# A change to a kernel

A Trainium2 kernel in raw Bass. Each change is traced through the code before it is run; then its result is given, and at the end why.

## The inputs

From the reference program:

~~~python
D_MODEL = 1024
BATCH = 1
SEQ = 1024
DEPTH = 2
N_MIXERS = 2
EXPAND = 2
D_INNER = EXPAND * D_MODEL
HEAD_SIZE = 64
N_HEADS = D_INNER // HEAD_SIZE
LORA_DECAY = 64
LORA_A = 64
LORA_V = 32
N_LERP = 6
CONV_WIDTH = 3
N_RWKV = (DEPTH + 1) // 2
N_CONV = DEPTH // 2
RMS_EPS = 1e-6
GN_EPS = 64e-5
L2_EPS = 1e-12
DEPTH_2 = 1
D_MIX = D_MODEL
ATT_HEADS = 8
ATT_HEAD_DIM = 64
ATT_WIDTH = ATT_HEADS * ATT_HEAD_DIM
KV_LATENT = 128
IDX_HEADS = 8
IDX_DIM = 32
TOPK_MAX = 256
Q_BLOCK = 128
SSM_WIDTH = D_MIX - ATT_WIDTH
GROUP_CH = 16
N_GROUPS = SSM_WIDTH // GROUP_CH
STATE = 64
DT_MIN = 0.001
DT_MAX = 0.1
LN_EPS = 1e-5
DEEPNORM_ALPHA = (2 * DEPTH_2) ** 0.25
DEEPNORM_BETA = (8 * DEPTH_2) ** -0.25
SPLITS = (ATT_WIDTH, KV_LATENT, IDX_HEADS * IDX_DIM, IDX_DIM, IDX_HEADS, ATT_WIDTH, SSM_WIDTH, SSM_WIDTH)
D_IN = sum(SPLITS)
_drawn_inputs = setup_inputs
def setup_inputs(seed=0):
    out = dict(first_inputs(seed))
    for name, value in second_inputs(seed + 1).items():
        if name != "x":
            out[name + "_2"] = value
    return out
def setup_inputs(seed=0):
    import zlib
    import numpy as np
    out = dict(_drawn_inputs(seed))
    spreads = {}
    factors = {'a_w1': 4.399,
     'a_w2': 4.371,
     'a_lnw': 4.951,
     'a_lnb': 4.961,
     'b_norm': 2.926,
     'final_norm': 2.872,
     'kv_norm_g_2': 8.0,
     'w_uk_2': 3.329,
     'w_uv_2': 2.762,
     'log_dt_2': 64.0,
     'a_re_2': 64.0,
     'a_im_2': 64.0,
     'b_re_2': 64.0,
     'b_im_2': 64.0,
     'c_re_2': 64.0,
     'c_im_2': 64.0,
     'b_glu_2': 64.0,
     'ln_b_2': 5.699}
    for name, (base, spread) in spreads.items():
        noise = np.random.default_rng([zlib.crc32(name.encode()), seed]).standard_normal(out[name].shape)
        drawn = base * np.exp(spread * noise) if base else spread * noise
        out[name] = __import__('jax').numpy.asarray(drawn.astype(out[name].dtype))
    for name, factor in factors.items():
        out[name] = (out[name] * factor).astype(out[name].dtype)
    return out
~~~

## The kernel

This version passes the check below. Parts that the changes do not touch are left out, as marked.

~~~python
import math
from contextlib import ExitStack
import concourse.bass as bass
from concourse import mybir
F32 = mybir.dt.float32
F32R = mybir.dt.float32r
ACT = mybir.ActivationFunctionType
ALU = mybir.AluOpType
P = 128
SEQ = 1024
D = 1024
DI = 2048
ND = D // P
NF = DI // P
HEAD = 64
HALF = 512
NHALF = SEQ // HALF
CH = 64
NCH = 4
PASS = NCH * CH
NPASS = HALF // PASS
CONV = 3
LORA = 64
RMS_EPS = 1e-6
GN_EPS = 64e-5
# ... lines 26 to 35 left out
        self.nc.all_engine_barrier()
def build_constants(nc, sb, block, s, scratch, base):
    k = dict(base)
# ... lines 39 to 45 stand in the diff
    def _(pool):
        count = [0]
        def step(ins):
            count[0] += 1
            ins.then_inc(s["const_step"], 1)
            pool.wait_ge(s["const_step"], count[0])
        def select(t, compare, base, pattern, mult, fill, blocks=None):
# ... lines 53 to 63 left out
        def by_head(name, src):
            for hd in range(2):
                r = slice(hd * HEAD, (hd + 1) * HEAD)
                step(nc.gpsimd.tensor_copy(k[name][r, :], src[r, r]))
# ... lines 68 to 70 left out
        step(nc.gpsimd.tensor_tensor(work[:, :], k["ident"][:, :], work[:, :], ALU.add))
# ... lines 72 to 81 left out
        by_head("neg16l", work)
        step(nc.gpsimd.tensor_tensor(work[:, :], k["b16"][:, :], k["b32"][:, :], ALU.subtract))
        select(work, ALU.is_ge, -1, [[-1, P]], 1, 0.0)
        by_head("neg32l", work)
        step(nc.gpsimd.tensor_tensor(work[:, :], k["b32"][:, :], k["b64"][:, :], ALU.subtract))
# ... lines 87 to 93 stand in the diff
def rwkv_block(nc, d, x1t, base):
    with ExitStack() as ctx:
        def sb(name, shape, dt=F32):
            return ctx.enter_context(nc.sbuf_tensor("a_" + name, shape, dt))
        s = Semaphores(nc, "a_")
        bank = [ctx.enter_context(nc.psum_tensor(f"a_bank{i}", [P, HALF], F32)) for i in range(8)]
# ... lines 100 to 109 left out
        yT = sb("yT", [P, NF, HALF])
        wt = sb("wt", [P, 4, ND, P])
        wo = [wt[:, 2 * i:2 * i + 2, :, :].rearrange("p a b c -> p (a b) c") for i in range(2)]
# ... lines 113 to 119 stand in the diff
            pair[i]["AR"] = sb(f"p{i}_AR", [P, NCH, 2, CH])
            pair[i]["pc"] = sb(f"p{i}_pc", [P, NVEC])
        trs = sb("trs", [P, 4, NCH, CH])
        tr = {n: trs[:, i, :, :] for i, n in enumerate("ABVK")}
        xtok = sb("xtok", [P, PASS // P, D])
        sc = {n: sb("sc_" + n, [P, NCH, CH]) for n in ("Arb", "Aak", "Ark", "M32", "M64")}
        iv1, iv2, pr12 = (sb(n, [P, 2, NCH, CH]) for n in ("iv_1", "iv_2", "pr_12"))
        iv = {"S1": iv1[:, 0, :, :], "E1": iv1[:, 1, :, :], "S2": iv2[:, 0, :, :], "E2": iv2[:, 1, :, :], "X": sb("iv_X", [P, NCH, CH])}
# ... lines 128 to 134 stand in the diff
        lwa1 = sb("lwa1", [P, ND, 2 * LORA])
        lwa1m = sb("lwa1m", [P, ND, 2 * LORA])
        ends = sb("ends", [P, 4, HALF])
        rows1 = ends[:, 0, 0:P]
        rows2 = ends[:, 0, P:2 * P]
        osb = [ends[:, i, :] for i in range(2)]
# ... lines 141 to 147 left out
        with nc.Block() as block:
            k = build_constants(nc, sb, block, s, [ends[:, 1, i * P:(i + 1) * P] for i in range(4)], base)
            @block.sync
            def _(sp):
                for i, n in enumerate(VEC):
                    src = d[n][0] if n != "a_rk" else d[n][0].rearrange("h n -> (h n)")
                    sp.dma_start(rows1[i * NF:(i + 1) * NF, :], src.rearrange("(r c) -> r c", c=P)).then_inc(s["rows"], 16)
                sp.dma_start(rows2[0:ND, :], d["a_norm"][0].rearrange("(r c) -> r c", c=P)).then_inc(s["rows"], 16)
                sp.dma_start(rows2[ND:7 * ND, :], d["a_mu"][0].rearrange("j (r c) -> (j r) c", c=P)).then_inc(s["rows"], 16)
# ... lines 157 to 159 left out
            def _(pe):
                pe.wait_ge(s["rows"], 16 * (len(VEC) + 2))
                pe.wait_ge(s["const"], 1)
                nv, nd = len(VEC) * NF, 7 * ND
                nc.tensor.transpose(bank[0][:, 0:nv], rows1[0:nv, :], k["ident"][0:nv, 0:nv]).then_inc(s["pg"], 1)
# ... lines 165 to 175 stand in the diff
                nc.vector.memset(S4[:, 2, :], 0.0).then_inc(s["bv"], 1)
                nc.vector.memset(S4[:, 3, :], 0.0).then_inc(s["xT"], 1)
                nc.vector.memset(S4[:, 4, :], 0.0).then_inc(s["bdR"], 1)
# ... lines 179 to 184 left out
                for cols, j in ((w_rows, 1), (a_rows, 4)):
                    nc.vector.tensor_tensor(lwa1m[:, :, cols], lwa1[:, :, cols], dcols[:, 1 + j, :].unsqueeze(2).to_broadcast([P, ND, LORA]), ALU.mult)
# ... lines 187 to 189 left out
            @block.scalar
            def _(act):
# ... lines 192 to 197 stand in the diff
                with eng.Fori(0, NPASS) as q:
                    ps = h * NPASS + q
                    before(ps, h)
                    first(ps * NF, 0, 0, ps)
                    step(ps * NF, 0, 0, q, ps * NF + 1)
                    with eng.Fori(0, NF // 2 - 1) as kk:
# ... lines 204 to 208 left out
        with nc.Block() as block:
# ... lines 210 to 239 left out
            def _(pe):
                mm, ident = nc.tensor.matmul, k["ident"]
                def before(ps, h):
# ... lines 243 to 254 left out
                    for c in range(ND):
                        pe.wait_ge(s["xx"], ps * ND + c + 1)
                        h_c, first, last = hT[:, c, 1:PASS + 1], c == 0, c == ND - 1
# ... lines 258 to 263 left out
                def at_tiles():
                    pe.wait_ge(s["const"], 1)
                def columns_of(o, src, col):
                    for c in range(NCH):
                        for rows in HEADS:
                            r = mm(o[rows, c:c + 1], src[rows, c * CH:(c + 1) * CH], col[rows, 0:1], start=True, stop=True)
                    return r
                def rows_of(o, col):
                    for c in range(NCH):
                        for rows in HEADS:
                            r = mm(o[rows, c * CH:(c + 1) * CH], col[rows, c:c + 1].to_broadcast([HEAD, CH]), ident[rows, rows], start=True, stop=True)
                    return r
                def by_head(o, lhs, src):
                    for rows in HEADS:
                        r = mm(o[rows, :], lhs[rows, 0:HEAD], src[rows, :], start=True, stop=True)
                    return r
# ... lines 280 to 299 left out
                def gate(m, lo, hi):
                    if lo == 0:
                        pe.wait_ge(s["wg"], (m + 1) * 16)
                        pe.wait_ge(s["gs"], m + 1)
# ... lines 304 to 306 left out
                def vals(m, lo, hi, bk=1):
                    if lo == 0:
                        pe.wait_ge(s["wv"], (m + 1) * 16)
                        if bk == 1:
                            pe.wait_ge(s["k2"], m + 1)
# ... lines 312 to 314 left out
                def key_norm(m):
                    there = pe.compute_val(m + 1)
                    at_tiles()
                    pe.wait_ge(s["ksq"], there)
                    columns_of(bank[6], t["ksq"], base["ones"]).then_inc(s["pss"], 1)
                def key_norm_out(m):
                    there = pe.compute_val(m + 1)
                    at_tiles()
                    pe.wait_ge(s["rn"], there)
                    rows_of(bank[6], col4["rinv"]).then_inc(s["prinv"], 1)
                def bonus_sum(m, e):
                    there = pe.compute_val(m + 1)
# ... lines 327 to 347 stand in the diff
                    gate(m, 0, ND)
                    receptance(m, 0, ND)
# ... lines 350 to 352 left out
                def step(n, par, p, q, m, p_before=None):
                    bdt, e2 = pair[par], pair[1 - par]
                    ready = pe.compute_val(n + 1)
                    def quad(bk, lhs, rhs, wide=CH, at=0):
                        for c in range(NCH):
# ... lines 358 to 367 stand in the diff
                            what(m, lo, hi)
                    A, R = bdt["AR"][:, :, 0, :], bdt["AR"][:, :, 1, :]
                    V = bdt["v"][:, :].rearrange("p (c n) -> p c n", n=CH)
                    AR = bdt["AR"][:, :, :, :].rearrange("p c w t -> p c (w t)")
                    two = pe.compute_val(n + 2)
                    at_tiles()
                    pe.wait_ge(s["bd"], two)
                    quad(3, bdt["B"], AR, 2 * CH).then_inc(s["N"], 1)
                    quad(4, A, bdt["B"]).then_inc(s["Mm"], 1)
                    two = pe.compute_val(n + 2)
                    at_tiles()
                    pe.wait_ge(s["bonus_out"], two)
                    quad(5, bdt["K"], AR, 2 * CH).then_inc(s["Aak"], 1)
                    chained = pe.compute_val(n * NCH + 1)
                    at_tiles()
                    pe.wait_ge(s["Sc"], chained)
# ... lines 384 to 391 stand in the diff
                    fill(keys, 0, 2)
# ... lines 393 to 446 stand in the diff
                    if m is not None:
                        key_norm_out(m)
                        at_tiles()
                        pe.wait_ge(s["Ark_out"], ready)
                        bonus_sum(m, e2)
# ... lines 452 to 462 stand in the diff
                    fill(vals, 2, 5)
                    def heads(bk, at, c, lhs, rhs, start, stop):
                        for rows in HEADS:
                            r = mm(bank[bk][rows, at + c * CH:at + (c + 1) * CH], lhs[rows, c, :], rhs[rows, c, :], start=start, stop=stop)
                        return r
                    at_tiles()
                    pe.wait_ge(s["P12"], ready)
                    quad(3, pr["P1"], tr["B"]).then_inc(s["pG"], 1)
                    if m is not None:
                        unit = pe.compute_val(m + 2)
                        at_tiles()
                        pe.wait_ge(s["bd"], unit)
# ... lines 475 to 482 left out
                    quad(5, pr["P1"], sc["Arb"]).then_inc(s["pR"], 1)
                    fill(vals, 5, ND)
                    if m is not None:
                        gated = pe.compute_val(m + 2)
                        at_tiles()
                        pe.wait_ge(s["gs"], gated)
                    at_tiles()
                    pe.wait_ge(s["G"], ready)
                    for c in range(NCH):
                        if c:
                            states = pe.compute_val(n * NCH + c + 1)
# ... lines 494 to 510 stand in the diff
                            n = h * ND + j * 2 + i
                            pe.wait_ge(s["dve_pass"], (h + 1) * NPASS + 1)
                            pe.wait_ge(s[f"wo{i}"], 16 * (h * (ND // 2) + j) + 16)
                            pe.wait_ge(s["osb"], n + 1)
                            for c in range(NF):
                                mm(bank[i][:, :], wo[i][:, c, :], yT[:, c, :], start=(c == 0), stop=False)
# ... lines 517 to 522 left out
            def _(act):
                a = nc.scalar.activation
                def before(ps, h):
                    act.wait_ge(s["dve_pass"], ps + 1)
                    for i in range(2):
                        act.wait_ge(s[f"x1t{i}"], 16 * (h * (ND // 2)) + 16)
                    for c in range(ND):
# ... lines 530 to 533 left out
                        a(sqt[c % 2][:, :], bank[c][:, 0:PASS], ACT.Square).then_inc(s["sq"], 1)
                    act.wait_ge(s["msq"], ps + 1)
                    a(t["var"][:, :], t["var"][:, :], ACT.Sqrt).then_inc(s["rms"], 1)
# ... lines 537 to 550 left out
                def keys(m, e):
                    act.wait_ge(s["pk"], m + 1)
                    a(t["ksq"][:, :], bank[1][:, 0:PASS], ACT.Square, scale=e["pc"][:, KK:KK + 1]).then_inc(s["ksq"], 1)
                    a(t["kk"][:, :], bank[1][:, 0:PASS], ACT.Copy, scale=e["pc"][:, KK:KK + 1]).then_inc(s["kr"], 1)
                def vals(m, e, bk=1):
                    act.wait_ge(s["pv"], m + 2)
                    act.wait_ge(s["bv"], m + 1)
                    a(e["v"][:, :], bank[bk][:, 0:PASS], ACT.Copy).then_inc(s["vcp"], 1)
                def bonus(m, e):
                    act.wait_ge(s["pbon"], m + 1)
                    a(e["bon"][:, :], bank[5][:, 0:PASS], ACT.Copy).then_inc(s["bonus_out"], 1)
                def gate(m, e):
                    act.wait_ge(s["pg"], m + 2)
                    act.wait_ge(s["tail"], m + 1)
                    a(e["gs"][:, :], bank[2][:, 0:PASS], ACT.Tanh, scale=0.5).then_inc(s["tg"], 1)
                def first(m, par, p, ps):
# ... lines 567 to 573 left out
                def step(n, par, p, q, m, p_before=None):
                    e = pair[1 - par]
                    def copy(tile, bk, done, scale=1.0):
# ... lines 577 to 592 stand in the diff
                    copy_two(iv2, 2, "S2E2")
                    act.wait_ge(s["pE4"], ready)
                    act.wait_ge(s["X1"], ready)
                    copy_two(iv1, 7, "S4E4")
                    if m is not None:
                        decays(m, e)
                    act.wait_ge(s["pE8"], ready)
                    copy(iv["E2"], 2, "E8")
                    if m is not None:
                        keys(m, e)
                    act.wait_ge(s["pZY"], 2 * n + 1)
# ... lines 604 to 611 stand in the diff
                        bonus(m, e)
                        gate(m, e)
                    act.wait_ge(s["pP12"], ready)
                    copy_two(pr12, 4, "P12", scale=-1.0)
# ... lines 616 to 624 stand in the diff
                            n = h * ND + j * 2 + i
                            act.wait_ge(s["dve_pass"], (h + 1) * NPASS + 1)
                            act.wait_ge(s["xres"], 16 * h + 16)
                            act.wait_ge(s["pout"], n + 1)
                            a(resid[i].rearrange("p (b n) -> p b n", n=P), xres[:, :, bass.ds((j * 2 + i) * P, P)], ACT.Copy).then_inc(s["resid"], 1)
                        for i in range(2):
                            n = h * ND + j * 2 + i
                            act.wait_ge(s["osb"], n + 3)
                            nc.scalar.dma_start(x1t[bass.ds((j * 2 + i) * P, P), bass.ds(h * HALF, HALF)], osb[i]).then_inc(s[f"x1t{i}"], 16)
# ... lines 634 to 637 left out
            def _(pool):
# ... lines 639 to 643 left out
                def before(ps, h):
                    for c in range(ND):
# ... lines 646 to 650 left out
                        if c:
                            pool.wait_ge(s["xx"], n)
                        else:
# ... lines 654 to 660 stand in the diff
                        root(n - 1)
                    if m is not None:
                        bonus(m, pair[1 - par])
                    else:
                        root(n)
                loops(pool, before, lambda m, par, p, ps: bonus(m, pair[par]), step, lambda h: None)
            @block.vector
            def _(v):
                tt, ts, stt = nc.vector.tensor_tensor, nc.vector.tensor_scalar, nc.vector.scalar_tensor_tensor
                def before(ps, h):
                    v.wait_ge(s["dve_pass"], ps + 1)
                    v.wait_ge(s["sq_used"], (ps + 1) * ND)
                    v.wait_ge(s["sq"], (ps + 1) * ND)
                    ts(t["var"][:, :], bank[0][:, 0:PASS], 1.0 / D, RMS_EPS, ALU.mult, ALU.add).then_inc(s["msq"], 1)
                    v.wait_ge(s["rms"], ps + 1)
                    nc.vector.reciprocal(t["var"][:, :], t["var"][:, :]).then_inc(s["rs"], 1)
# ... lines 677 to 699 left out
                    nc.vector.tensor_tensor_scan(t["Ls"][:, :], k["chunk_keep"][:, :], t["sg"][:, :], 0.0, ALU.mult, ALU.add).then_inc(s["Ls"], 1)
# ... lines 701 to 722 left out
                def bonus_keys(m, e):
                    v.wait_ge(s["prk"], m + 2)
                    stt(e["bon"][:, :], bank[0][:, 0:PASS], e["pc"][:, RK:RK + 1], t["k2"][:, :], ALU.mult, ALU.mult).then_inc(s["rkp"], 1)
                    side_by_side(e, 1, bank[0][:, 0:PASS], e["eL"]).then_inc(s["bdR"], 1)
                def clamp(m):
                    v.wait_ge(s["pss"], m + 1)
                    ts(col4["ss"][:, :], bank[6][:, 0:NCH], L2_EPS * L2_EPS, None, ALU.max).then_inc(s["ssm"], 1)
                    v.wait_ge(s["ssm"], m + 1)
                    nc.vector.reciprocal(col4["rinv"][:, :], col4["ss"][:, :]).then_inc(s["rn"], 1)
                def unit_keys(m, e):
                    v.wait_ge(s["prinv"], m + 1)
                    v.wait_ge(s["kan"], m + 1)
                    tt(e["B"][:, :, :].rearrange("p c n -> p (c n)"), bank[6][:, 0:PASS], t["as"][:, :], ALU.mult).then_inc(s["bd"], 1)
                def gate(m, e):
                    v.wait_ge(s["tg"], m + 1)
                    ts(e["gs"][:, :], e["gs"][:, :], 0.5, 0.5, ALU.mult, ALU.add).then_inc(s["sgg"], 1)
                    v.wait_ge(s["sgg"], m + 1)
                    tt(e["gs"][:, :], bank[2][:, 0:PASS], e["gs"][:, :], ALU.mult).then_inc(s["gs"], 1)
                def first(m, par, p, ps):
# ... lines 742 to 748 left out
                    gate(m, e)
                def step(n, par, p, q, m, p_before=None):
# ... lines 751 to 765 stand in the diff
                        v.wait_ge(s["ybv"], n + 1)
                        v.wait_ge(s["gs"], n + 2)
                        o = yT[:, bass.ds(p, 1), bass.ds(q * PASS, PASS)].rearrange("p o n -> p (o n)")
                        tt(o, t["yn"][:, :], e["gs"][:, :], ALU.mult).then_inc(s["tail"], 1)
                    def four(bk):
                        return bank[bk][:, 0:PASS].rearrange("p (c n) -> p c n", n=CH)
                    def same(mask):
                        return k[mask][:, :].unsqueeze(1).to_broadcast([P, NCH, CH])
                    def masked(tile, bk, mask):
                        return tt(tile[:, :, :], four(bk), same(mask), ALU.mult)
                    def add_to_x(after, psum_ready, x_ready):
                        v.wait_ge(s[psum_ready], ready)
                        v.wait_ge(s[x_ready], ready)
                        x = iv["X"][:, :, :].rearrange("p a b -> p (a b)")
                        tt(x, bank[3][:, 0:PASS], x, ALU.add).then_inc(s[after], 1)
                    def masked_heads(tile, bk, w, mask):
                        src = bank[bk][:, :].rearrange("p (c w t) -> p c w t", c=NCH, w=2)
                        return tt(tile[:, :, :], src[:, :, w, :], same(mask), ALU.mult)
                    v.wait_ge(s["N"], ready)
# ... lines 785 to 790 stand in the diff
                    masked(sc["M32"], 4, "neg32l")
                    masked(sc["M64"], 4, "neg64l").then_inc(s["M64"], 1)
                    v.wait_ge(s["Aak"], ready)
# ... lines 794 to 800 stand in the diff
                    if m is not None:
                        rates(m, e2)
                    add_to_x("X4", "pX4", "X2")
                    if p_before is not None:
                        tail(n - 1, e2, p_before)
                    add_to_x("X8", "pX8", "X4")
# ... lines 807 to 809 left out
                    v.wait_ge(s["Sc"], n * NCH + 1)
                    v.wait_ge(s["py"], n + 1)
                    ts(S4[:, 0, :], S_all[:, bass.ds(p, 1), :].rearrange("p o n -> p (o n)"), 1.0, None, ALU.mult).then_inc(s["Sload"], 1)
# ... lines 813 to 819 stand in the diff
                    def ends():
                        return e["eL"][:, CH - 1:PASS:CH].unsqueeze(2).to_broadcast([P, NCH, CH])
                    v.wait_ge(s["pG"], ready)
                    v.wait_ge(s["Sload"], ready)
                    tt(pr["G"][:, :, :], same("diag"), four(3), ALU.add).then_inc(s["G"], 1)
                    v.wait_ge(s["pH"], ready)
                    tt(pr["H"][:, :, :], four(6), ends(), ALU.mult).then_inc(s["H"], 1)
                    v.wait_ge(s["pR"], ready)
                    tt(e["AR"][:, :, 1, :], e["AR"][:, :, 1, :], four(5), ALU.add).then_inc(s["R"], 1)
                    v.wait_ge(s["H"], ready)
                    for c in range(NCH):
                        v.wait_ge(s["pS"], n * NCH + c + 1)
                        stt(S4[:, c + 1, :], bank[7][:, c * CH:(c + 1) * CH], e["eL"][:, (c + 1) * CH - 1:(c + 1) * CH], pr["H"][:, c, :], ALU.mult, ALU.add).then_inc(s["Sc"], 1)
                    v.wait_ge(s["Sc"], (n + 1) * NCH + 1)
# ... lines 834 to 839 stand in the diff
                def after(h):
                    with v.Fori(0, ND // 2) as j:
                        for i in range(2):
# ... lines 843 to 845 left out
                            nc.vector.tensor_copy(osb[i], bank[i][:, :]).then_inc(s["osb"], 1)
                loops(v, before, first, step, after)
        s.give_back()
def conv_block(nc, d, x1t, xT, base):
    with ExitStack() as ctx:
        def sb(name, shape, dt=F32):
            return ctx.enter_context(nc.sbuf_tensor("b_" + name, shape, dt))
        s = Semaphores(nc, "b_")
        bank = [ctx.enter_context(nc.psum_tensor(f"b_bank{i}", [P, HALF], F32)) for i in range(6)]
        wide = ctx.enter_context(nc.psum_tensor("b_wide", [P, SEQ], F32))
# ... lines 856 to 867 left out
        rows = sb("rows", [P, P])
        cols = sb("cols", [P, 2 * ND + CONV * NF])
# ... lines 870 to 881 left out
        def low(eng, l, x, rounded):
# ... lines 883 to 904 left out
        with nc.Block() as block:
# ... lines 906 to 927 left out
                nc.tensor.transpose(bank[0][:, 0:nrow], rows[0:nrow, :], base["ident"][0:nrow, 0:nrow]).then_inc(s["cols"], 1)
                for i in range(4):
                    nc.tensor.transpose(bank[4][:, 0:nrow], rows[0:nrow, :], base["ident"][0:nrow, 0:nrow]).then_inc(s[f"p{i}"], 1)
                nc.tensor.transpose(bank[4][:, 0:nrow], rows[0:nrow, :], base["ident"][0:nrow, 0:nrow]).then_inc(s["pout"], 2)
# ... lines 932 to 1013 left out
            def _(v):
# ... lines 1015 to 1023 left out
                def normed(h, c):
                    n = h * ND + c
                    if n >= 2:
                        v.wait_ge(s["hL"], n - 1)
                    stt(ht[c % 2][:, :], xT[:, c, tokens(h)], cols[:, c:c + 1], rs[:, tokens(h)], ALU.mult, ALU.mult).then_inc(s["ht"], 1)
# ... lines 1029 to 1101 left out
GRP, STATES, GCH = 32, 64, 16
# ... lines 1103 to 1107 left out
IH, IDIM = 8, 32
# ... lines 1109 to 1127 left out
def s5_block(nc, d, xT, base, mixed, latent, gate_a):
    w_in = d["w_in_2"][0].rearrange("(k q) n -> q k n", q=P)
    with ExitStack() as outer:
        y2 = outer.enter_context(nc.sbuf_tensor("s_y2", [P, SUB, SSM], F32))
        with ExitStack() as ctx:
            def sb(name, shape, dt=F32):
                return ctx.enter_context(nc.sbuf_tensor("s_" + name, shape, dt))
# ... lines 1135 to 1149 left out
            wide = sub.enter_context(nc.psum_tensor("s_wide", [P, 2 * HALF], F32))
# ... lines 1151 to 1159 left out
            dg = sp1("dg", [GCH, GRP])
# ... lines 1161 to 1193 left out
                            m = nc.tensor.transpose(bank[2 + i][:, b * P:(b + 1) * P], t[:, b, :], base["ident"][:, :])
                        m.then_inc(s["cT"], 1)
                    pe.wait_ge(s["ldd"], 16)
                    nc.tensor.transpose(bank[4][0:GCH, 0:GRP], dr[:, :], base["ident"][0:GRP, 0:GRP]).then_inc(s["dT"], 1)
                    pe.wait_ge(s["pw"], 1)
                    for i in range(NK):
                        m = nc.tensor.transpose(wide[:, i * GRP:(i + 1) * GRP], pw[:, i, :], base["ident"][0:GRP, 0:GRP])
# ... lines 1201 to 1322 left out
                            m = nc.tensor.transpose(turned[:, g * P:(g + 1) * P], u4[:, g, :, :].rearrange("p i c -> p (i c)"), base["ident"][:, :])
# ... lines 1324 to 1326 left out
                            m = nc.tensor.transpose(turned_b[:, g * P:(g + 1) * P], stb[:, g, :, :].rearrange("p i c -> p (i c)"), base["ident"][:, :])
# ... lines 1328 to 1427 left out
        with ExitStack() as ctx:
            def sb(name, shape, dt=F32):
                return ctx.enter_context(nc.sbuf_tensor("g_" + name, shape, dt))
            s = Semaphores(nc, "g_")
            bank = [ctx.enter_context(nc.psum_tensor(f"g_bank{i}", [P, SEQ], F32)) for i in range(4)]
            NE = SSM // P
# ... lines 1434 to 1436 left out
            rows = sb("rows", [2 * NE, P])
# ... lines 1438 to 1441 left out
            sg = sb("sg", [P, SEQ])
# ... lines 1443 to 1458 left out
                    nc.tensor.transpose(bank[3][:, 0:2 * NE], rows[:, :], base["ident"][0:2 * NE, 0:2 * NE]).then_inc(s["bT"], 1)
# ... lines 1460 to 1464 left out
                            m = nc.tensor.transpose(bank[j % 2][:, e * P:(e + 1) * P], y2[:, j, e * P:(e + 1) * P], base["ident"][:, :])
# ... lines 1466 to 1534 left out
def attention_block(nc, d, xT, base, mixed, latent, gaT):
    with ExitStack() as ctx:
        def sb(name, shape, dt=F32):
            return ctx.enter_context(nc.sbuf_tensor("t_" + name, shape, dt))
# ... lines 1539 to 1550 left out
        with ExitStack() as sub:
# ... lines 1552 to 1557 left out
            sg = sb2("sg", [P, SEQ])
# ... lines 1559 to 1571 left out
                        m = nc.tensor.transpose(big[1][:, b * P:(b + 1) * P], latent[:, 3, b * P:(b + 1) * P], base["ident"][:, :])
# ... lines 1573 to 1575 left out
                        m = nc.tensor.transpose(po[1][:, h * P:(h + 1) * P], wuk[:, 2 * h:2 * h + 2, :].rearrange("p a b -> p (a b)"), base["ident"][:, :])
# ... lines 1577 to 1594 left out
                        m = nc.tensor.transpose(tp[:, b * P:(b + 1) * P], cT[:, b * P:(b + 1) * P], base["ident"][:, :])
# ... lines 1596 to 1630 left out
        with ExitStack() as sub:
# ... lines 1632 to 1650 left out
            with nc.Block() as block:
                @block.tensor
                def _(pe):
# ... lines 1654 to 1660 left out
                    def index(k):
                        b, h = divmod(k, IH)
                        pe.wait_ge(s["pT"], k + 1)
                        rows = slice((h % 4) * IDIM, (h % 4 + 1) * IDIM)
# ... lines 1665 to 1667 left out
                    def turn(k):
                        pe.wait_ge(s["exp"], k + 1)
                        if k:
                            pe.wait_ge(s["pT"], k)
                            pe.wait_ge(s["rl"], min(k, ISLOTS))
                        for j in range(k // AH + 1):
                            m = nc.tensor.transpose(tp[:, j * P:(j + 1) * P], sm[k % 2][:, j * P:(j + 1) * P], base["ident"][:, :])
                        m.then_inc(s["tr"], 1)
# ... lines 1676 to 1693 left out
                            m = nc.tensor.transpose(po[1][:, j * P:(j + 1) * P], att[:, j * P:(j + 1) * P], base["ident"][:, :])
# ... lines 1695 to 1780 left out
                def _(v):
# ... lines 1782 to 1797 left out
                    def choose(b, h):
                        sc = score[b % 2][:, 0:keys(b)]
# ... lines 1800 to 1833 left out
        def sb(name, shape, dt=F32):
            return ctx.enter_context(nc.sbuf_tensor("o_" + name, shape, dt))
        s = Semaphores(nc, "o_")
        bank = [ctx.enter_context(nc.psum_tensor(f"o_bank{i}", [P, D], F32)) for i in range(2)]
# ... lines 1838 to 1933 left out
~~~

## The check

Each version is built for the chip and then run in the instruction-level simulator with its race detector on. The run must end, and the outputs must be finite and agree with the reference within bounds. A version can fail by a data race, a semaphore race, a deadlock, NaN or inf, wrong values, a read of memory that it has not written, or a refusal by the build. The simulator fills memory that was never written with NaN and refuses most reads of bytes that still belong to an earlier tile.

## Change 1, to the kernel above

~~~diff
--- before.py
+++ after.py
@@ -39,7 +39,6 @@
     per_head = ("diag", "center", "upper_incl", "upper", "neg16u", "neg16l", "neg32l", "neg64l")
     k.update((n, sb("const_" + n, [P, CH], F32)) for n in per_head)
     k["minus_half"] = sb("const_minus_half", [P, 1], F32)
-    k["mean_col"] = sb("const_mean_col", [P, 1], F32)
     k.update((n, scratch[i]) for i, n in enumerate(("b16", "b32", "b64", "work")))
     k["chunk_keep"] = sb("const_chunk_keep", [P, PASS], F32)
     @block.gpsimd
@@ -87,7 +86,6 @@
         select(work, ALU.is_ge, -1, [[-1, P]], 1, 0.0)
         by_head("neg64l", work)
         step(nc.gpsimd.memset(k["minus_half"][:, :], -0.5))
-        step(nc.gpsimd.memset(k["mean_col"][:, :], 1.0 / HEAD))
         step(nc.gpsimd.memset(k["chunk_keep"][:, :], 1.0))
         nc.gpsimd.memset(k["chunk_keep"][:, 0:PASS:CH], 0.0).then_inc(s["const"], 1)
     return k
@@ -113,7 +111,7 @@
         lwa2 = sb("lwa2", [2 * LORA, 2, P])
         hwa = sb("hwa", [2 * LORA, PASS])
         w_rows, a_rows = slice(0, LORA), slice(LORA, 2 * LORA)
-        t = {n: sb("t_" + n, [P, PASS]) for n in ("sg", "Ls", "eN", "eLp", "as", "ksq", "kk", "k2", "y", "ysq", "var", "yn", "yc")}
+        t = {n: sb("t_" + n, [P, PASS]) for n in ("sg", "Ls", "eN", "eLp", "as", "ksq", "kk", "k2", "y", "ysq", "var", "yn")}
         pair = [{n: sb(f"p{i}_{n}", [P, PASS]) for n in ("eL", "v", "bon", "gs")} for i in range(2)]
         for i in range(2):
             pair[i].update((n, sb(f"p{i}_{n}", [P, NCH, CH])) for n in "BK")
@@ -128,7 +126,8 @@
         iv["Z"], iv["Y"] = iv["S1"], iv["E1"]
         pr = {n: sb("pr_" + n, [P, NCH, CH]) for n in ("W0", "G", "H")}
         pr["P1"], pr["P2"] = pr12[:, 0, :, :], pr12[:, 1, :, :]
-        col4 = {n: sb("c4_" + n, [P, NCH]) for n in ("var", "rstd", "ss", "rinv")}
+        col4 = {n: sb("c4_" + n, [P, NCH]) for n in ("sum", "var", "rstd", "ss", "rinv")}
+        dg = sb("dg", [P, NCH, CH])
         ln = sb("ln", [P, 2])
         S4 = sb("S4", [P, NCH + 1, CH])
         S_all = sb("S_all", [P, NF, CH])
@@ -165,11 +164,13 @@
                 nc.tensor.transpose(bank[1][:, 0:nd], rows2[0:nd, :], k["ident"][0:nd, 0:nd]).then_inc(s["pout"], 2)
             @block.vector
             def _(v):
-                first = [("x1t0", 16), ("x1t1", 16), ("osb", 2), ("bd", 1), ("gs", 1), ("Yout", 1), ("dve_pass", 1), ("tail", 2), ("Sc", 1), ("py", 1)]
+                first = [("x1t0", 16), ("x1t1", 16), ("osb", 2), ("bd", 1), ("gs", 1), ("Yout", 1), ("dve_pass", 1), ("tail", 2), ("Sc", 1), ("py", 1), ("prs", 1), ("var", 1)]
                 first = [(s[name], count) for name, count in first]
                 for i, (sem, count) in enumerate(first):
                     nc.vector.memset(iv["X"][:, 0, i:i + 1], 0.0).then_inc(sem, count)
                 nc.vector.memset(S_all[:, :, :], 0.0)
+                for i in (2, 4):
+                    nc.vector.memset(bank[i][:, :], 0.0)
                 nc.vector.memset(lwa2[:, :, :], 0.0).then_inc(s["lwa2_zero"], 1)
                 nc.vector.memset(S4[:, 0, :], 0.0).then_inc(s["prk"], 1)
                 nc.vector.memset(S4[:, 1, :], 0.0).then_inc(s["pv"], 1)
@@ -192,6 +193,7 @@
                 act.wait_ge(s["const"], 1)
                 nc.scalar.activation(t["y"][:, 0:1], k["ident"][:, 0:1], ACT.Copy).then_inc(s["bonus_out"], 1)
                 nc.scalar.activation(t["ysq"][:, 0:1], k["ident"][:, 0:1], ACT.Copy).then_inc(s["resid"], 2)
+        BLOCKS = [(slice(g * 32, (g + 1) * 32), slice(g % 2 * 32, g % 2 * 32 + 32)) for g in range(4)]
         HEADS = [slice(i * HEAD, (i + 1) * HEAD) for i in range(2)]
         def loops(eng, before, first, step, after):
             with eng.Fori(0, NHALF) as h:
@@ -327,21 +329,15 @@
                     at_tiles()
                     pe.wait_ge(s["rkp"], there)
                     by_head(bank[5][:, 0:PASS], base["ones"], e["bon"]).then_inc(s["pbon"], 1)
-                def center(n):
-                    there = pe.compute_val(n + 2)
-                    at_tiles()
-                    pe.wait_ge(s["Yout"], there)
-                    by_head(bank[6][:, 0:PASS], k["center"], t["y"]).then_inc(s["pyc"], 1)
-                def variance(n):
-                    there = pe.compute_val(n + 1)
-                    at_tiles()
-                    pe.wait_ge(s["ysq"], there)
-                    columns_of(bank[6], t["ysq"], k["mean_col"]).then_inc(s["pvar"], 1)
-                def deviation(n):
-                    there = pe.compute_val(n + 1)
-                    at_tiles()
-                    pe.wait_ge(s["rstd"], there)
-                    rows_of(bank[6][:, PASS:], col4["rstd"]).then_inc(s["prs"], 1)
+                def normed(n):
+                    there, copied = pe.compute_val(n + 1), pe.compute_val(n + 2)
+                    at_tiles()
+                    pe.wait_ge(s["diag"], there)
+                    pe.wait_ge(s["Yout"], copied)
+                    for c in range(NCH):
+                        for rows in HEADS:
+                            r = mm(bank[6][rows, c * CH:(c + 1) * CH], t["y"][rows, c * CH:(c + 1) * CH], dg[rows, c, :], start=True, stop=True)
+                    r.then_inc(s["prs"], 1)
                 def first(m, par, p, ps):
                     low_rank(m)
                     pe.wait_ge(s["xg"], ps * ND + ND)
@@ -358,10 +354,33 @@
                             for rows in HEADS:
                                 r = mm(bank[bk][rows, at + c * wide:at + (c + 1) * wide], lhs[rows, c, :], rhs[rows, c, :], start=True, stop=True)
                         return r
-                    def turn(bk, src, at=0):
+                    def turn(bk, src, at=0, by=k["diag"]):
                         for c in range(NCH):
                             for rows in HEADS:
-                                r = mm(bank[bk][rows, at + c * CH:at + (c + 1) * CH], src[rows, c, :], ident[rows, rows], start=True, stop=True)
+                                r = mm(bank[bk][rows, at + c * CH:at + (c + 1) * CH], src[rows, c, :], by[rows, :], start=True, stop=True)
+                        return r
+                    def blocks(bk, lhs, rhs, at=0):
+                        for c in range(NCH):
+                            for rows, cols in BLOCKS:
+                                r = mm(bank[bk][rows, at + c * CH:at + (c + 1) * CH][:, cols], lhs[rows, c, cols], rhs[rows, c, cols], start=True, stop=True)
+                        return r
+                    def turn_blocks(bk, src, at=0):
+                        for c in range(NCH):
+                            for rows, cols in BLOCKS:
+                                r = mm(bank[bk][rows, at + c * CH:at + (c + 1) * CH][:, cols], src[rows, c, cols], ident[rows, rows], start=True, stop=True)
+                        return r
+                    def corner(bk, lhs, rhs, inner):
+                        for c in range(NCH):
+                            for hd in range(2):
+                                up, low = (slice(hd * HEAD + i * 32, hd * HEAD + (i + 1) * 32) for i in range(2))
+                                src, left = (low, slice(0, 32)) if inner else (up, slice(0, 32))
+                                r = mm(bank[bk][up, c * CH + 32:(c + 1) * CH], lhs[src, c, left], rhs[src, c, 32:CH], start=True, stop=True)
+                        return r
+                    def turn_upper(bk, src):
+                        for c in range(NCH):
+                            for hd in range(2):
+                                up = slice(hd * HEAD, hd * HEAD + 32)
+                                r = mm(bank[bk][up, c * CH:c * CH + 32], src[up, c, 0:32], ident[up, up], start=True, stop=True)
                         return r
                     def fill(what, lo, hi):
                         if m is not None:
@@ -384,8 +403,6 @@
                     pe.wait_ge(s["vcp"], ready)
                     turn(7, A)
                     turn(7, bdt["B"], PASS).then_inc(s["trAB"], 1)
-                    if p_before is not None:
-                        center(n - 1)
                     if m is not None:
                         low_rank(m)
                         pe.wait_ge(s["vcp"], n + 1)
@@ -393,54 +410,52 @@
                     at_tiles()
                     pe.wait_ge(s["S1E1"], ready)
                     pe.wait_ge(s["Yout"], ready)
-                    quad(2, iv["E1"], iv["S1"])
-                    quad(2, iv["S1"], iv["E1"], at=PASS).then_inc(s["pE2"], 1)
-                    if p_before is not None:
-                        variance(n - 1)
+                    blocks(2, iv["E1"], iv["S1"])
+                    blocks(2, iv["S1"], iv["E1"], at=PASS).then_inc(s["pE2"], 1)
                     fill(keys, 2, 6)
                     at_tiles()
                     pe.wait_ge(s["S2E2"], ready)
                     pe.wait_ge(s["Arb_out"], ready)
-                    quad(3, iv["E2"], iv["X"]).then_inc(s["pX2"], 1)
+                    blocks(3, iv["E2"], iv["X"]).then_inc(s["pX2"], 1)
                     at_tiles()
                     pe.wait_ge(s["trAB_out"], ready)
-                    quad(7, iv["E2"], iv["S2"])
-                    quad(7, iv["S2"], iv["E2"], at=PASS).then_inc(s["pE4"], 1)
+                    blocks(7, iv["E2"], iv["S2"])
+                    blocks(7, iv["S2"], iv["E2"], at=PASS).then_inc(s["pE4"], 1)
                     if p_before is not None:
-                        deviation(n - 1)
+                        normed(n - 1)
                     fill(keys, 6, ND)
                     fill(receptance, 0, 2)
                     at_tiles()
                     pe.wait_ge(s["S4E4"], ready)
-                    quad(2, iv["S1"], iv["E1"]).then_inc(s["pE8"], 1)
+                    blocks(2, iv["S1"], iv["E1"]).then_inc(s["pE8"], 1)
                     at_tiles()
                     pe.wait_ge(s["X2"], ready)
-                    quad(3, iv["E1"], iv["X"]).then_inc(s["pX4"], 1)
+                    blocks(3, iv["E1"], iv["X"]).then_inc(s["pX4"], 1)
                     fill(receptance, 2, 6)
                     at_tiles()
                     pe.wait_ge(s["E8"], ready)
                     pe.wait_ge(s["X4"], ready)
-                    quad(3, iv["E2"], iv["X"]).then_inc(s["pX8"], 1)
+                    blocks(3, iv["E2"], iv["X"]).then_inc(s["pX8"], 1)
                     fill(receptance, 6, ND)
                     fill(gate, 0, 2)
                     at_tiles()
                     pe.wait_ge(s["X8"], ready)
                     pe.wait_ge(s["M64"], ready)
-                    quad(4, sc["M32"], iv["X"])
-                    turn(4, iv["X"], PASS).then_inc(s["pZY"], 1)
-                    turn(7, V)
+                    blocks(4, sc["M32"], iv["X"])
+                    turn_blocks(4, iv["X"], PASS).then_inc(s["pZY"], 1)
+                    turn(7, V, by=k["center"])
                     turn(7, bdt["K"], PASS).then_inc(s["trVK"], 1)
                     if m is not None:
                         key_norm(m)
                     merged = pe.compute_val(2 * n + 1)
                     at_tiles()
                     pe.wait_ge(s["ZY"], merged)
-                    quad(3, iv["Y"], iv["Z"]).then_inc(s["pX32"], 1)
+                    blocks(3, iv["Y"], iv["Z"]).then_inc(s["pX32"], 1)
                     fill(gate, 2, 6)
                     at_tiles()
                     pe.wait_ge(s["X32"], ready)
-                    quad(4, sc["M64"], iv["X"])
-                    turn(4, iv["X"], PASS).then_inc(s["pZY"], 1)
+                    corner(4, sc["M64"], iv["X"], True).then_inc(s["pZ"], 1)
+                    turn_upper(3, iv["X"]).then_inc(s["pZY"], 1)
                     at_tiles()
                     pe.wait_ge(s["trVK_out"], ready)
                     quad(7, sc["Aak"], tr["V"]).then_inc(s["pW0"], 1)
@@ -452,11 +467,12 @@
                     merged = pe.compute_val(2 * n + 2)
                     at_tiles()
                     pe.wait_ge(s["ZY"], merged)
-                    quad(3, iv["Y"], iv["Z"]).then_inc(s["pTT"], 1)
+                    corner(3, iv["Y"], iv["Z"], False).then_inc(s["pTT"], 1)
                     fill(gate, 6, ND)
                     fill(vals, 0, 2)
                     at_tiles()
                     pe.wait_ge(s["TT"], ready)
+                    pe.wait_ge(s["X_zero"], ready)
                     pe.wait_ge(s["W0c"], ready)
                     quad(4, iv["X"], tr["A"])
                     quad(4, iv["X"], pr["W0"], at=PASS).then_inc(s["pP12"], 1)
@@ -494,17 +510,15 @@
                             at_tiles()
                             pe.wait_ge(s["Sc"], states)
                         heads(7, 0, c, pr["G"], S4, True, True).then_inc(s["pS"], 1)
-                        heads(2, 0, c, tr["V"], sc["Ark"], True, False)
-                        heads(2, 0, c, pr["P2"], sc["Arb"], False, False)
+                        heads(2, 0, c, sc["Ark"], tr["V"], True, False)
+                        heads(2, 0, c, sc["Arb"], pr["P2"], False, False)
                         if c == 0:
                             at_tiles()
                             pe.wait_ge(s["R"], ready)
-                        o = heads(2, 0, c, S4, R, False, True)
+                        o = heads(2, 0, c, R, S4, False, True)
                     o.then_inc(s["py"], 1)
                     if m is None:
-                        center(n)
-                        variance(n)
-                        deviation(n)
+                        normed(n)
                 def after(h):
                     with pe.Fori(0, ND // 2) as j:
                         for i in range(2):
@@ -577,16 +591,9 @@
                         return a(tile[:, :, :].rearrange("p a b -> p (a b)"), bank[bk][:, 0:PASS], ACT.Copy, scale=scale).then_inc(s[done], 1)
                     def copy_two(tiles, bk, done, scale=1.0):
                         return a(tiles[:, :, :, :].rearrange("p w a b -> p (w a b)"), bank[bk][:, :], ACT.Copy, scale=scale).then_inc(s[done], 1)
-                    def squares(n):
-                        act.wait_ge(s["pyc"], n + 1)
-                        act.wait_ge(s["tail"], n + 2)
-                        a(t["yc"][:, :], bank[6][:, 0:PASS], ACT.Copy)
-                        a(t["ysq"][:, :], bank[6][:, 0:PASS], ACT.Square).then_inc(s["ysq"], 1)
                     ready = n + 1
                     act.wait_ge(s["trAB"], ready)
                     copy_two(trs[:, 0:2, :, :], 7, "trAB_out")
-                    if p_before is not None:
-                        squares(n - 1)
                     if m is not None:
                         rates(m, e)
                     act.wait_ge(s["pE2"], ready)
@@ -604,8 +611,10 @@
                     copy_two(iv1, 4, "ZY")
                     act.wait_ge(s["trVK"], ready)
                     copy_two(trs[:, 2:4, :, :], 7, "trVK_out")
+                    act.wait_ge(s["pZ"], ready)
+                    copy(iv["Z"], 4, "Zc")
                     act.wait_ge(s["pZY"], 2 * n + 2)
-                    copy_two(iv1, 4, "ZY")
+                    copy(iv["Y"], 3, "ZY")
                     act.wait_ge(s["pW0"], ready)
                     copy(pr["W0"], 7, "W0c")
                     if m is not None:
@@ -616,9 +625,13 @@
                     if m is not None:
                         vals(m, e)
                     act.wait_ge(s["py"], n + 2)
+                    act.wait_ge(s["prs"], n + 1)
+                    act.wait_ge(s["var"], n + 1)
+                    for c in range(NCH):
+                        cols = slice(c * CH, (c + 1) * CH)
+                        o = a(t["ysq"][:, cols], bank[2][:, cols], ACT.Square, accum_out=col4["sum"][:, c:c + 1])
+                    o.then_inc(s["ysq"], 1)
                     a(t["y"][:, :], bank[2][:, 0:PASS], ACT.Copy).then_inc(s["Yout"], 1)
-                    if m is None:
-                        squares(n)
                 def after(h):
                     with act.Fori(0, ND // 2) as j:
                         for i in range(2):
@@ -654,7 +667,7 @@
                             pool.wait_ge(s["bv"], ps * NF + 1)
                         nc.gpsimd.tensor_tensor(xx[c % 2][:, :], hT[:, c, 0:PASS], hT[:, c, 1:PASS + 1], ALU.subtract).then_inc(s["xx"], 1)
                 def root(n):
-                    pool.wait_ge(s["var"], n + 1)
+                    pool.wait_ge(s["var"], n + 2)
                     nc.gpsimd.tensor_tensor(col4["rstd"][:, :], col4["var"][:, :], k["minus_half"][:, :].to_broadcast([P, NCH]), ALU.pow).then_inc(s["rstd"], 1)
                 def step(n, par, p, q, m, p_before=None):
                     if p_before is not None:
@@ -751,15 +764,17 @@
                     ready = n + 1
                     e, e2 = pair[par], pair[1 - par]
                     def spread(n):
-                        v.wait_ge(s["pvar"], n + 1)
-                        ts(col4["var"][:, :], bank[6][:, 0:NCH], GN_EPS, None, ALU.add).then_inc(s["var"], 1)
+                        v.wait_ge(s["ysq"], n + 1)
+                        ts(col4["var"][:, :], col4["sum"][:, :], 1.0 / HEAD, GN_EPS, ALU.mult, ALU.add).then_inc(s["var"], 1)
+                    def scales(n):
+                        v.wait_ge(s["rstd"], n + 1)
+                        v.wait_ge(s["prs"], n + 1)
+                        tt(dg[:, :, :], same("diag"), col4["rstd"][:, :].unsqueeze(2).to_broadcast([P, NCH, CH]), ALU.mult).then_inc(s["diag"], 1)
                     def tail(n, e, p):
                         ts(ln[:, :], pcols[:, LNW:LNB + 1, bass.ds(p, 1)].rearrange("p a o -> p (a o)"), 1.0, None, ALU.mult).then_inc(s["ln"], 1)
-                        v.wait_ge(s["prs"], n + 1)
-                        tt(t["yn"][:, :], bank[6][:, PASS:], t["yc"][:, :], ALU.mult).then_inc(s["yn"], 1)
+                        v.wait_ge(s["prs"], n + 2)
                         v.wait_ge(s["ln"], n + 1)
-                        v.wait_ge(s["yn"], n + 1)
-                        ts(t["yn"][:, :], t["yn"][:, :], ln[:, 0:1], ln[:, 1:2], ALU.mult, ALU.add).then_inc(s["ynw"], 1)
+                        ts(t["yn"][:, :], bank[6][:, 0:PASS], ln[:, 0:1], ln[:, 1:2], ALU.mult, ALU.add).then_inc(s["ynw"], 1)
                         v.wait_ge(s["ynw"], n + 1)
                         v.wait_ge(s["bv"], n + 2)
                         tt(t["yn"][:, :], t["yn"][:, :], e["bon"][:, :], ALU.add).then_inc(s["ybv"], 1)
@@ -785,6 +800,8 @@
                     masked_heads(iv["S1"], 3, 0, "neg16u").then_inc(s["S1"], 1)
                     v.wait_ge(s["Mm"], ready)
                     masked(iv["E1"], 4, "neg16l").then_inc(s["S1E1"], 1)
+                    if p_before is not None:
+                        spread(n - 1)
                     v.wait_ge(s["S1"], ready)
                     tt(iv["X"][:, :, :], iv["S1"][:, :, :], same("diag"), ALU.add).then_inc(s["X1"], 1)
                     masked_heads(sc["Arb"], 3, 1, "upper_incl").then_inc(s["Arb_out"], 1)
@@ -794,7 +811,7 @@
                     masked_heads(sc["Aak"], 5, 0, "upper")
                     masked_heads(sc["Ark"], 5, 1, "upper_incl").then_inc(s["Ark_out"], 1)
                     if p_before is not None:
-                        spread(n - 1)
+                        scales(n - 1)
                     if m is not None:
                         columns(m, e2, p + 1)
                     add_to_x("X2", "pX2", "X1")
@@ -813,7 +830,16 @@
                     if m is not None:
                         clamp(m)
                     add_to_x("X32", "pX32", "X8")
-                    add_to_x("TT", "pTT", "X32")
+                    v.wait_ge(s["X32"], ready)
+                    for hd in range(2):
+                        low = slice(hd * HEAD + 32, (hd + 1) * HEAD)
+                        o = nc.vector.memset(iv["X"][low, :, 0:32], 0.0)
+                    o.then_inc(s["X_zero"], 1)
+                    v.wait_ge(s["pTT"], ready)
+                    for hd in range(2):
+                        up = slice(hd * HEAD, hd * HEAD + 32)
+                        o = nc.vector.tensor_copy(iv["X"][up, :, 32:CH], four(3)[up, :, 32:CH])
+                    o.then_inc(s["TT"], 1)
                     if m is not None:
                         unit_keys(m, e2)
                         gate(m, e2)
@@ -834,6 +860,7 @@
                     ts(S_all[:, bass.ds(p, 1), :].rearrange("p o n -> p (o n)"), S4[:, NCH, :], 1.0, None, ALU.mult).then_inc(s["Ssave"], 1)
                     if m is None:
                         spread(n)
+                        scales(n)
                         tail(n, e, p)
                         v.wait_ge(s["tail"], n + 3)
                         nc.vector.memset(t["sg"][:, 0:1], 0.0).then_inc(s["dve_pass"], 1)
~~~

### Trace

1. Hunks in order.
- Constants: `mean_col` goes; `t["yc"]` goes; `col4["sum"]` and `dg` [P,4,64] arrive.
- Setup: `prs` and `var` each start at 1; banks 2 and 4 are set to zero by VectorE.
- `BLOCKS`: four 32-row quadrants with their diagonal 32 columns.
- PE: `center/variance/deviation` become `normed` (bank 6, `dg`); `turn` takes `by`; new `blocks`, `turn_blocks`, `corner`, `turn_upper`; the inverse chain in banks 2, 3, 4, 7 uses them; new semaphores `pZ`, `X_zero`; V is turned through `center`; the y matmuls swap operands.
- ACT: `squares` goes; `Zc` and a one-tile `ZY`; Square with `accum_out`, then the y copy.
- Pool: `root` waits `var` n+2.
- DVE: `spread` moves up, `scales` is new, `tail` reads bank 6 directly, X's last merge becomes a memset and a copy.

2. Is the new normalisation the same arithmetic? `turn(7, V, by=k["center"])` gives V.T @ center: tokens on partitions, values centred over the head. W0, P2, H and the state are linear in that V on the value side, and the state starts from zero, so y is centred as well. The old product V.T @ Ark was [value, token]; `heads(2, 0, c, sc["Ark"], tr["V"], ...)` gives [token, value], and the P2 and `R, S4` lines swap alike. The sum over 64 columns per chunk is a token's sum of squares; times 1/64 plus GN_EPS is the variance. `normed` computes y.T @ (diag·rstd), which restores [value, token] scaled per token. The per-partition ln weights then fit. The values agree.

3. Are the 32-blocks enough? S1, E1 are masked to 16-blocks and M32 to 32-blocks, so X through X32 has its true values only in the diagonal 32-blocks. `blocks` computes just those. Question: `add_to_x` reads all of `bank[3][:, 0:PASS]`, whose off-diagonal places still hold the N product. So X gets finite garbage there. Each later `blocks` matmul takes X as `rhs[rows, c, cols]` on the diagonal, and `turn_blocks` too, so it does not spread.

4. The 64 merge. `corner(4, M64, X, True)`: rows 32-63, left columns 0:32, right 32:64, out on rows 0-31 columns 32:64, which is M64.T X. `turn_upper` puts X[up,0:32] transposed into bank 3. `corner(3, Y, Z, False)` gives X·Z in the upper right block. VectorE copies this over X[up, :, 32:64], where the true old value was zero, and zeroes X[low, :, 0:32]. Both garbage blocks are replaced before `quad(4, iv["X"], ...)`, which waits `TT` and `X_zero`.

5. Is the memset of X racing with PE? It waits `X32`, after `pX32`, so the block matmuls before it are done (matmuls complete in program order). `corner(4)` and `turn_upper` may run beside it, but they read X[low, 32:64] and X[up, 0:32]; the memset writes X[low, 0:32]. Disjoint bytes. The copy waits `pTT`, behind all these reads.

6. Are unwritten PSUM bytes read? At n=0 `copy_two(iv2, 2)` reads all 512 columns; the blocks fill half. The memset of bank 2 covers the rest. Bank 4 right half, read by `copy_two(iv1, 4, "ZY")`, is likewise covered. Bank 7 is filled by `turn(7, A)` and `turn(7, B, PASS)`; bank 3 by `quad(3, B, AR, 2*CH)`. By the Trainium skill's PSUM page, `first_mm` clears bits and leaves data, so stale columns remain readable.

7. Banks 3 and 4 between engines. PE writes bank 4 in `corner` after `ZY` 2n+1, when ACT has read it. `turn_upper` writes bank 3 after `X32`, the last DVE read. ACT copies Z after `pZ` and Y after `pZY` 2n+2; `corner(3)` waits `ZY` 2n+2, later on ACT's FIFO than the Z copy, so the unwaited `Zc` loses nothing. Bank 4 is rewritten only after `TT`, which lies behind that. `ZY` still rises twice per step.

8. Row tiles. Blocks write quadrant g from row tile g, so no two row tiles share a bank × quadrant. `corner` inner reads rows 32 and 96 and writes quadrants 0 and 2 of bank 4; the earlier bank 4 writes from rows 0 and 64 are behind the `X32` wait. The TensorE page allows start partitions 0/32/64/96, so tile 96 is legal.

9. Counts, n=0: `var` is 1, ACT waits `var` 1 and `prs` 1, both from setup; `ysq` becomes 1, `Yout` 2. At n=1: `spread(0)` waits `ysq` 1, makes `var` 2; `root(0)` waits `var` 2, makes `rstd` 1; `scales(0)` waits `rstd` 1 and `prs` 1, makes `diag` 1; `normed(0)` waits `diag` 1 and `Yout` 2, makes `prs` 2; `tail(0)` waits `prs` 2; ACT at the end of step 1 waits `prs` 2 and `var` 2. At n=15 (m None): `spread(14)` and `normed(14)` run early in the step, then `spread(15)`, `scales(15)`, `normed(15)` close it, leaving `prs` and `var` 17. Step 16 has p_before None and ACT waits 17. Consistent.

10. Can these waits lock? DVE stops at `scales(n-1)` before X2. It needs Pool, which opens step n with `root(n-1)`, needing only the earlier `spread`. Pool's preceding `bonus` belongs to step n-1; its body is left out. PE's `normed` comes after `pX2` and `pE4`, and asks DVE only for `diag`, issued before X2. ACT's new waits are at its step end. No cycle shows.

11. Reuse of buffers. `sum` is rewritten after `var` n+1 (reader done); y after `prs` n+1; `dg` after `prs` n+1; `var` after the DVE has passed `rstd`; `rstd` by `root(n)` after `spread(n)`, behind `scales(n-1)` in DVE order.

12. Bank 6. `normed(n-1)` waits `diag`, behind the DVE's H and unit-key reads of step n-1. `key_norm(m)` overwrites it after PE's wait on `X8`, which the DVE raises after `tail(n-1)` has read it. At a pass end `tail` precedes `dve_pass`, on which ACT's next `before` waits ahead of any `ksq`.

13. Removed waits. `center`'s early `Yout` wait stood before `low_rank`; the wait `s["Yout"], ready` remains before the bank 2 blocks. The bank of `low_rank` is left out. `squares` waited `pyc` and `tail`; `decays` after it writes the pair tile `eL` of n-1, and `trAB` is behind PE's `Sc` wait n·NCH+1, hence behind the eL reads.

14. Operands: DVE and ACT take one PSUM input each; `accum_out` is fp32 in SBUF; memset and copy start at 0, 32, 64, 96. Space: `dg` replaces `yc` byte for byte, and 16 bytes of `sum` replace 4.

15. Weighing: no fault was found. The riskiest access is the partly written bank 3 read into X with stale off-diagonals; it is closed by the `X_zero` memset, the `TT` copy and PE's waits on both. Remaining doubt lies in the unprinted `low_rank` and in the builder's treatment of 32-row tiles. The forecast is a pass.

Verdict before the run: it passes the check (chance of passing: 81 in 100).

### Result

The version passed the check. It also gave the right result on a Trainium2 chip.

## Why change 1 passed

A near version read memory that it had not written, or went out of bounds:

~~~text
RuntimeError: Attempt to read data for psum tensor a_bank2 (id: 3) accessed memory that's partially uninitialized
~~~

From that version to this one (the hunks that bear on the fault; 6 others are left out):

~~~diff
--- before.py
+++ after.py
@@ -170,4 +170,6 @@
                     nc.vector.memset(iv["X"][:, 0, i:i + 1], 0.0).then_inc(sem, count)
                 nc.vector.memset(S_all[:, :, :], 0.0)
+                for i in (2, 4):
+                    nc.vector.memset(bank[i][:, :], 0.0)
                 nc.vector.memset(lwa2[:, :, :], 0.0).then_inc(s["lwa2_zero"], 1)
                 nc.vector.memset(S4[:, 0, :], 0.0).then_inc(s["prk"], 1)
~~~

The easiest place to break is the first inverse step. At n = 0 `blocks(2, iv["E1"], iv["S1"])` and `blocks(2, iv["S1"], iv["E1"], at=PASS)` write, in each partition, 32 of every 64 columns: 4 × 32 = 128 in each half of bank 2. `copy_two(iv2, 2, "S2E2")` then reads `bank[bk][:, :]`, all 512. The old `quad` wrote all of them.

What keeps it right is `nc.vector.memset(bank[i][:, :], 0.0)` for `i in (2, 4)`, in the setup block. The near version lacks these lines, and its message names `a_bank2` as partially uninitialized. The message does not name the instruction; that copy is likely. The left half was probably written before, since `before` reads `bank[c][:, 0:PASS]`, so likely the 128 off-diagonal columns of the right half were missing. Bank 4 has the same shape, with `turn_blocks(4, iv["X"], PASS)` and `copy_two(iv1, 4, "ZY")`; no run that lacks only its memset is shown.

The deciding rule comes from the checker: a copy out of a bank must find every byte that it reads written. Stale finite values do no harm, because until `X_zero` and `TT` replace the rest of X, later matmuls read only diagonal blocks of X, and the off-diagonal blocks that `corner` reads, of `M64` and of Z, are freshly written.

The trace in hindsight. The forecast was right. Step 6 decided it: it names the half-filled bank 2, the 512-column copy and the memset that covers the rest, which is the near version's fault. Step 10 is false in "ACT's new waits are at its step end": only the waits on `prs` and `var` are there. `act.wait_ge(s["pZ"], ready)` stands mid-step, before the wait on `pZY` 2n+2. It closes no cycle, since `corner(4, ...)` raises `pZ` before `turn_upper` raises `pZY`. Step 15 picks bank 3 as the riskiest access; the run shows bank 2. The counts of step 9 recompute: 1 + 16 = 17 for `prs` and `var`. Step 13 left the bank of `low_rank` open because its lines are left out; the pass, on the chip too, settles that doubt and the one over 32-row tiles.

To carry over. When a full-tile matmul is cut down to diagonal blocks but the evacuating copy still reads the whole PSUM bank, count the columns written before the first read and find who writes the rest. Then check that no later matmul uses the stale blocks.
